# Rescheduling the second-norm row writes on the vector engine around the expert-choice top-k search

A Trainium2 kernel in raw Bass, reviewed for correctness before it was run.

## The reference

~~~python
import math
import jax, jax.numpy as jnp
from jax import lax
import numpy as np
D_MODEL = 1024
BATCH = 1
SEQ = 256
DEPTH = 1
DEC_BATCH = 1
DEC_SEQ = 512
PAST_LEN = 128
GLA_HEADS = 4
GLA_DK = 64
GLA_DV = 128
GLA_GATE_RANK = 16
GLA_TAU = 16.0
GLA_CHUNK = 64
DIFF_HEADS = 4
DIFF_DH = 64
DIFF_DV = 2 * DIFF_DH
Q_BLOCK = 128
ROPE_THETA = 10000.0
N_EXPERTS = 16
EC_FACTOR = 2
D_EXPERT = 2 * D_MODEL
RMS_EPS = 1e-6
GLA_QK = GLA_HEADS * GLA_DK
GLA_V = GLA_HEADS * GLA_DV
DIFF_QK = DIFF_HEADS * 2 * DIFF_DH
DIFF_V = DIFF_HEADS * DIFF_DV
MIX_WIDTH = GLA_V + DIFF_V
IN_SIZES = (GLA_QK, GLA_QK, GLA_V, GLA_V, GLA_GATE_RANK, GLA_GATE_RANK, DIFF_QK, DIFF_QK, DIFF_V)
IN_WIDTH = sum(IN_SIZES)
kernel_name = "hymba_gla_diffattn_ec_moe_encoder"
def rms_norm(x, gain):
    xf = x.astype(jnp.float32)
    y = xf * lax.rsqrt(jnp.mean(xf * xf, axis=-1, keepdims=True) + RMS_EPS)
    return y * gain.astype(jnp.float32)
def lambda_init(layer):
    return 0.8 - 0.6 * math.exp(-0.3 * layer)
def apply_rope(x):
    T, dh = x.shape[1], x.shape[-1]
    inv_freq = jnp.power(ROPE_THETA, -jnp.arange(0, dh, 2, dtype=jnp.float32) / dh)
    ang = jnp.arange(T, dtype=jnp.float32)[:, None] * inv_freq[None, :]
    cos = jnp.cos(ang)[None, :, None, None, :]
    sin = jnp.sin(ang)[None, :, None, None, :]
    x1, x2 = x[..., : dh // 2], x[..., dh // 2:]
    return jnp.concatenate([x1 * cos - x2 * sin, x2 * cos + x1 * sin], axis=-1)
def gla_chunked(q, k, v, log_a, strict):
    B, T, H, DK = q.shape
    DV = v.shape[-1]
    C = GLA_CHUNK
    N = T // C
    def blk(t):
        return t.reshape(B, N, C, H, t.shape[-1]).transpose(0, 3, 1, 2, 4).astype(jnp.float32)
    q, k, v, log_a = blk(q), blk(k), blk(v), blk(log_a)
    b = jnp.cumsum(log_a, axis=3)
    b_mid = b[:, :, :, C // 2 - 1: C // 2, :]
    b_last = b[:, :, :, C - 1: C, :]
    scores = jnp.einsum('bhncd,bhnsd->bhncs', q * jnp.exp(b - b_mid), k * jnp.exp(b_mid - b))
    idx = jnp.arange(C)
    mask = (idx[:, None] > idx[None, :]) if strict else (idx[:, None] >= idx[None, :])
    scores = jnp.where(mask, scores, 0.0)
    o_intra = jnp.einsum('bhncs,bhnse->bhnce', scores, v)
    u = jnp.einsum('bhncd,bhnce->nbhde', k * jnp.exp(b_last - b), v)
    decay = jnp.exp(b_last[:, :, :, 0, :]).transpose(2, 0, 1, 3)
    def step(s, inp):
        d, du = inp
        return d[..., None] * s + du, s
    s0 = jnp.zeros((B, H, DK, DV), jnp.float32)
    _, s_prev = lax.scan(step, s0, (decay, u))
    o_inter = jnp.einsum('bhncd,nbhde->bhnce', q * jnp.exp(b), s_prev)
    o = o_intra + o_inter
    return o.transpose(0, 2, 3, 1, 4).reshape(B, T, H, DV)
def gla_mixer(q, k, v, og, lr_f, lr_b, wg_f, bg_f, wg_b, bg_b, norm_g):
    B, T, _ = q.shape
    q = q.reshape(B, T, GLA_HEADS, GLA_DK).astype(jnp.float32) * (GLA_DK ** -0.5)
    k = k.reshape(B, T, GLA_HEADS, GLA_DK)
    v = v.reshape(B, T, GLA_HEADS, GLA_DV)
    z_f = (lr_f @ wg_f).astype(jnp.float32) + bg_f.astype(jnp.float32)
    z_b = (lr_b @ wg_b).astype(jnp.float32) + bg_b.astype(jnp.float32)
    la_f = (jax.nn.log_sigmoid(z_f) / GLA_TAU).reshape(B, T, GLA_HEADS, GLA_DK)
    la_b = (jax.nn.log_sigmoid(z_b) / GLA_TAU).reshape(B, T, GLA_HEADS, GLA_DK)
    o_f = gla_chunked(q, k, v, la_f, False)
    fl = lambda t: jnp.flip(t, axis=1)
    o_b = fl(gla_chunked(fl(q), fl(k), fl(v), fl(la_b), True))
    o = rms_norm(o_f + o_b, norm_g).reshape(B, T, GLA_V)
    return o * jax.nn.silu(og.astype(jnp.float32))
def diff_attention(q, k, v, qn_g, kn_g, lq1, lk1, lq2, lk2, norm_g, lam_init):
    B, T, _ = q.shape
    q = q.reshape(B, T, DIFF_HEADS, 2, DIFF_DH)
    k = k.reshape(B, T, DIFF_HEADS, 2, DIFF_DH)
    v = v.reshape(B, T, DIFF_HEADS, DIFF_DV).astype(jnp.float32)
    q = apply_rope(rms_norm(q, qn_g)) * (DIFF_DH ** -0.5)
    k = apply_rope(rms_norm(k, kn_g))
    f32 = jnp.float32
    lam = (jnp.exp(jnp.sum(lq1.astype(f32) * lk1.astype(f32)))
           - jnp.exp(jnp.sum(lq2.astype(f32) * lk2.astype(f32))) + lam_init)
    nb = T // Q_BLOCK
    qb = q.reshape(B, nb, Q_BLOCK, DIFF_HEADS, 2, DIFF_DH).transpose(1, 0, 2, 3, 4, 5)
    def block(qblk):
        s = jnp.einsum('bqhmd,bkhmd->bhmqk', qblk, k)
        p = jax.nn.softmax(s, axis=-1)
        w = p[:, :, 0] - lam * p[:, :, 1]
        return jnp.einsum('bhqk,bkhe->bqhe', w, v)
    o = lax.map(block, qb)
    o = o.transpose(1, 0, 2, 3, 4).reshape(B, T, DIFF_HEADS, DIFF_DV)
    o = rms_norm(o, norm_g) * (1.0 - lam_init)
    return o.reshape(B, T, DIFF_V)
def expert_choice_ffn(h, w_router, w_gate, w_up, w_down):
    B, T, D = h.shape
    n = B * T
    cap = max(1, EC_FACTOR * n // N_EXPERTS)
    xt = h.reshape(n, D)
    aff = jax.nn.softmax((xt @ w_router).astype(jnp.float32), axis=-1)
    gates, idx = lax.top_k(aff.T, cap)
    xe = xt[idx]
    a = jnp.einsum('ecd,edf->ecf', xe, w_gate)
    u = jnp.einsum('ecd,edf->ecf', xe, w_up)
    ye = jnp.einsum('ecf,efd->ecd', jax.nn.silu(a) * u, w_down).astype(jnp.float32)
    ye = ye * gates[..., None]
    out = jnp.zeros((n, D), jnp.float32).at[idx.reshape(-1)].add(ye.reshape(-1, D))
    return out.reshape(B, T, D)
def encoder_layer(x, layer, norm1_g, w_in, gla_wg_f, gla_bg_f, gla_wg_b, gla_bg_b, gla_norm_g,
                  qk_norm_q, qk_norm_k, lambda_q1, lambda_k1, lambda_q2, lambda_k2, diff_norm_g,
                  w_out, norm2_g, w_router, w_gate, w_up, w_down):
    dt = x.dtype
    h = rms_norm(x, norm1_g).astype(dt)
    proj = h @ w_in
    offs = [int(o) for o in np.cumsum(IN_SIZES)[:-1]]
    gq, gk, gv, gog, glr_f, glr_b, dq, dk, dv = jnp.split(proj, offs, axis=-1)
    a = gla_mixer(gq, gk, gv, gog, glr_f, glr_b, gla_wg_f, gla_bg_f, gla_wg_b, gla_bg_b, gla_norm_g)
    d = diff_attention(dq, dk, dv, qk_norm_q, qk_norm_k, lambda_q1, lambda_k1, lambda_q2,
                       lambda_k2, diff_norm_g, lambda_init(layer))
    mix = jnp.concatenate([a, d], axis=-1).astype(dt)
    x = x + (mix @ w_out).astype(dt)
    h2 = rms_norm(x, norm2_g).astype(dt)
    x = x + expert_choice_ffn(h2, w_router, w_gate, w_up, w_down).astype(dt)
    return x
def setup_inputs(seed: int = 0) -> dict:
    key = jax.random.key(seed)
    ks = jax.random.split(key, 24)
    f32 = jnp.float32
    nrm = lambda k, shape, scale: jax.random.normal(k, shape, f32) * scale
    gain = lambda k, n: 1.0 + 0.01 * jax.random.normal(k, (DEPTH, n), f32)
    return {
        "x_prompt": jax.random.normal(ks[0], (BATCH, SEQ, D_MODEL), f32),
        "x_sample": jax.random.normal(ks[1], (DEC_BATCH, DEC_SEQ, D_MODEL), f32),
        "norm1_g": gain(ks[2], D_MODEL),
        "w_in": nrm(ks[3], (DEPTH, D_MODEL, IN_WIDTH), D_MODEL ** -0.5),
        "gla_wg_f": nrm(ks[4], (DEPTH, GLA_GATE_RANK, GLA_QK), GLA_GATE_RANK ** -0.5),
        "gla_bg_f": nrm(ks[5], (DEPTH, GLA_QK), 0.1),
        "gla_wg_b": nrm(ks[6], (DEPTH, GLA_GATE_RANK, GLA_QK), GLA_GATE_RANK ** -0.5),
        "gla_bg_b": nrm(ks[7], (DEPTH, GLA_QK), 0.1),
        "gla_norm_g": gain(ks[8], GLA_DV),
        "qk_norm_q": gain(ks[9], DIFF_DH),
        "qk_norm_k": gain(ks[10], DIFF_DH),
        "lambda_q1": nrm(ks[11], (DEPTH, DIFF_DH), 0.1),
        "lambda_k1": nrm(ks[12], (DEPTH, DIFF_DH), 0.1),
        "lambda_q2": nrm(ks[13], (DEPTH, DIFF_DH), 0.1),
        "lambda_k2": nrm(ks[14], (DEPTH, DIFF_DH), 0.1),
        "diff_norm_g": gain(ks[15], DIFF_DV),
        "w_out": nrm(ks[16], (DEPTH, MIX_WIDTH, D_MODEL), MIX_WIDTH ** -0.5),
        "norm2_g": gain(ks[17], D_MODEL),
        "w_router": nrm(ks[18], (DEPTH, D_MODEL, N_EXPERTS), D_MODEL ** -0.5),
        "w_gate": nrm(ks[19], (DEPTH, N_EXPERTS, D_MODEL, D_EXPERT), D_MODEL ** -0.5),
        "w_up": nrm(ks[20], (DEPTH, N_EXPERTS, D_MODEL, D_EXPERT), D_MODEL ** -0.5),
        "w_down": nrm(ks[21], (DEPTH, N_EXPERTS, D_EXPERT, D_MODEL), D_EXPERT ** -0.5),
    }
def reference(x_prompt, x_sample, norm1_g, w_in, gla_wg_f, gla_bg_f, gla_wg_b, gla_bg_b,
              gla_norm_g, qk_norm_q, qk_norm_k, lambda_q1, lambda_k1, lambda_q2, lambda_k2,
              diff_norm_g, w_out, norm2_g, w_router, w_gate, w_up, w_down):
    y_prompt = x_prompt
    y_sample = x_sample
    for l in range(DEPTH):
        lw = (norm1_g[l], w_in[l], gla_wg_f[l], gla_bg_f[l], gla_wg_b[l], gla_bg_b[l],
              gla_norm_g[l], qk_norm_q[l], qk_norm_k[l], lambda_q1[l], lambda_k1[l],
              lambda_q2[l], lambda_k2[l], diff_norm_g[l], w_out[l], norm2_g[l],
              w_router[l], w_gate[l], w_up[l], w_down[l])
        y_prompt = encoder_layer(y_prompt, l, *lw)
        y_sample = encoder_layer(y_sample, l, *lw)
    return (y_prompt, y_sample)
_drawn_inputs = setup_inputs
def setup_inputs(seed=0):
    import zlib
    import numpy as np
    out = dict(_drawn_inputs(seed))
    spreads = {}
    factors = {'norm1_g': 3.751,
     'gla_bg_f': 3.957,
     'gla_bg_b': 3.818,
     'gla_norm_g': 28.106,
     'qk_norm_q': 5.307,
     'qk_norm_k': 6.133,
     'lambda_k2': 2.758,
     'diff_norm_g': 97.638,
     'norm2_g': 17.052}
    for name, (base, spread) in spreads.items():
        noise = np.random.default_rng([zlib.crc32(name.encode()), seed]).standard_normal(out[name].shape)
        drawn = base * np.exp(spread * noise) if base else spread * noise
        out[name] = __import__('jax').numpy.asarray(drawn.astype(out[name].dtype))
    for name, factor in factors.items():
        out[name] = (out[name] * factor).astype(out[name].dtype)
    return out
~~~

## The kernel before

This version passed the check below.

Parts that the change does not touch are left out, as marked.

~~~python
from contextlib import ExitStack
import numpy as np
import concourse.bass as bass
from concourse import mybir
from concourse.alu_op_type import AluOpType as ALU
ACT = mybir.ActivationFunctionType
F32 = mybir.dt.float32
F32R = mybir.dt.float32r
U32 = mybir.dt.uint32
AX_X = mybir.AxisListType.X
P = 128
D = 1024
KD = D // P
T_PROMPT, T_SAMPLE = 256, 512
TOK = T_PROMPT + T_SAMPLE
NT = TOK // P
GROUPS = ((0, 2), (2, 4))
HEADS = 4
DK, DV = 64, 128
RANK = 16
CHUNK = 64
NCH = TOK // CHUNK
SL = 512
C_QK, C_V, C_OG, C_LR = 0, 512, 1024, 1536
C_DQ, C_DK, C_DV = 1568, 2080, 2592
SLICES = (C_QK, C_V, C_DQ, C_OG, C_DK, C_DV)
FIRST = 2
BODY = 4 * NT
ORDER = (2, 3, 4, 5, 0, 1)
POS = {t: p for p, t in enumerate(ORDER)}
FILL = {1: [("unit", 0, 0)], 3: [("unit", 1, 0)],
# ... lines 32 to 37 left out
STEP = {x: i for i, xs in FILL.items() for x in xs}
HALF_LOWS = {8: (0,), 9: (1,), 10: (2,), 11: (3,), 12: (4,), 13: (5,), 14: (6,), 15: (7,)}
LAST_HALVES = ((0, 0), (0, 1), (1, 0), (1, 1))
LAST_BANK = {(0, 0): 4, (0, 1): 5, (1, 0): 6, (1, 1): 1}
EPS = 1e-6
TAU = 16.0
LAM_INIT = 0.2
NE = 16
FE = 2 * D
CAP_P, CAP_S = 2 * T_PROMPT // NE, 2 * T_SAMPLE // NE
CAP = CAP_P + CAP_S
FS = 512
NS = FE // FS
FC = FS // P
NQ = NE * NS
RAW = 8
CONV = 4
AHEAD = 3
TW = 2048
# ... lines 57 to 102 left out
def build(nc, a, y_prompt, y_sample, h2_prompt, h2_sample):
    ctx = ExitStack()
    with ctx:
        def sb(name, shape, dt=F32):
            return ctx.enter_context(nc.sbuf_tensor(name, shape, dt))
        def sem(name):
            return ctx.enter_context(nc.semaphore(name))
        ps = ctx.enter_context(nc.psum_tensor("ps", [P, 8, 512], F32))
# ... lines 111 to 130 left out
        Q = at("Q", 65536, [P, HEADS, TOK])
        K = at("K", 77824, [P, HEADS, TOK])
        V = at("V", 90112, [P, NT, SL])
        VD = at("VD", 77824, [P, NT, SL])
        QT = at("QT", 114688, [P, HEADS, TOK])
        KT = at("KT", 126976, [P, HEADS, TOK])
        OA = at("OA", 65536, [P, HEADS, NT, DV])
        OG = at("OG", 102400, [P, NT, SL])
        OD = at("OD", 90112, [P, NT, SL])
# ... lines 140 to 142 left out
        X = at("X", 139264, [P, NT, D])
# ... lines 144 to 187 left out
        XE = at("XE", 188416, [P, D])
        tabf = at("tabf", 208896, [P, 4 * CAP])
        GR = 96
# ... lines 191 to 264 left out
        UNITS = tile_plan()
        NCONST = 17
# ... lines 267 to 277 left out
        LR_COPIED = freed_count(unit_of("lr", 0, 1))
        n_free_a = sum(evacuated_by(k[0]) == "act" for k in UNITS)
        n_free_q = sum(evacuated_by(k[0]) == "scaled" for k in UNITS)
        TILES = weight_plan()
        NTI = len(TILES)
# ... lines 283 to 286 left out
        FILLED = [x for xs in FILL.values() for x in xs]
        HALVES = [x for x in FILLED if x[0] == "half"] + [("half", t, f) for t, f in LAST_HALVES]
        BANKS, EARLIER = [], []
# ... lines 290 to 321 left out
        ATT = [(g, h, t) for g in (1, 0) for t in range(GROUPS[g][1]) for h in range(HEADS)]
# ... lines 323 to 421 left out
        def _(pool):
# ... lines 423 to 433 left out
            def swap_halves(v):
# ... lines 435 to 438 left out
                B = tabs[:, 2 * s + 1, pos, :]
# ... lines 440 to 1243 left out
        def _(dve):
# ... lines 1245 to 1403 left out
                                      gains[:, m, :].unsqueeze(1).broadcast_to([P, 4, DK]),
                                      ALU.mult).then_inc(s_tab, 1)
            ch.mark(dve.tensor_tensor_reduce(lamv[:, 0, :], lamv[:, 0, :], lamv[:, 1, :], 1.0, 0.0,
                                             ALU.mult, ALU.add, nlam[:, 0:1]))
            dve.tensor_tensor_reduce(lamv[:, 2, :], lamv[:, 2, :], lamv[:, 3, :], 1.0, 0.0,
                                     ALU.mult, ALU.add, nlam[:, 1:2]).then_inc(s_lamd, 1)
            dve.tensor_scalar(ogc[:, 1:2], ogc[:, 1:2], 1.0 - LAM_INIT, None, ALU.mult).then_inc(s_ogc, 1)
            dve.wait_ge(s_lame, 1)
            ch.link(dve.tensor_tensor(nlam[:, 0:1], nlam[:, 3:4], nlam[:, 2:3], ALU.subtract))
            ch.mark(dve.tensor_scalar(nlam[:, 0:1], nlam[:, 0:1], -LAM_INIT, None, ALU.add))
            below_zero(0)
            sums(0)
            backward_sums(0)
            chunk_ends(0)
            query_factors(0)
            key_factors(0)
            low_parts(2)
            dve.wait_ge(s_zero, 1)
            dve.wait_ge(s_tab, 4)
            for i in range(BODY):
                h, t = i // NT, i % NT
                if i == 0:
                    mask(0, 0)
                    mask(0, 1)
                v = rotary(i)
                turning = t == NT - 1 and h + 1 < HEADS
                if turning:
                    low_parts(FIRST + h + 1)
                    mask(h + 1, 0)
                if v is not None:
                    sum_squares(v)
                if turning:
                    mask(h + 1, 1)
                if t == 3 and h + 1 < HEADS:
                    backward_sums(h + 1)
                if t == 4 and h + 1 < HEADS:
                    query_factors(h + 1)
                if v is not None:
                    inverse_roots(v)
                if t == 3 and h + 1 < HEADS:
                    chunk_ends(h + 1)
                if t == 4 and h + 1 < HEADS:
                    key_factors(h + 1)
                if rotary(i - 1) is not None:
                    cosine_half(rotary(i - 1))
                    rope_add(rotary(i - 1))
                if t == 1:
                    if h + 1 < HEADS:
                        below_zero(h + 1)
                    carry(h, 0)
                    carry(h, 1)
                if t == 2 and h + 1 < HEADS:
                    sums(h + 1)
                if i == 3 * NT + 2:
                    dve.wait_ge(s_u, 2 * HEADS)
                    for m in range(HEADS - 1):
                        gla_squares(m)
                if i == 3 * NT + 3:
                    dve.wait_ge(s_ogc, 1)
                    for k in range(KD):
                        wout_low_part(0, k)
            gla_squares(HEADS - 1)
            def newton(root, sums, work, n=DV):
                ch.link(dve.scalar_tensor_tensor(work, sums, n * EPS, root, ALU.add, ALU.mult))
                ch.link(dve.scalar_tensor_tensor(work, work, -0.5 / n, root, ALU.mult, ALU.mult))
                ch.link(dve.scalar_tensor_tensor(root, work, 1.5, root, ALU.add, ALU.mult))
            def gla_mixed(t):
                if t == ORDER[0]:
                    dve.wait_ge(s_ego, 1)
                for h in range(HEADS):
                    last = dve.scalar_tensor_tensor(OA[:, h, t, :], OA[:, h, t, :], roots[:, t, h:h + 1],
                                                    OG[:, t, h * DV:(h + 1) * DV], ALU.mult, ALU.mult)
                last.then_inc(s_mixa, 1)
            def gla_turned_low(t):
                dve.wait_ge(s_mha, POS[t] + 1)
                dve.tensor_tensor(MTl[:, t, :, :], ps[:, fill_bank(("turn", t, 0)), :]
                                  .rearrange("p (k c) -> p k c", k=4),
                                  MTh[:, :, t * P:(t + 1) * P].bitcast(F32), ALU.subtract).then_inc(s_mla, 1)
            def gla_half_added(x):
                _, t, f = x
                dve.wait_ge(s_opa, HALVES.index(x) + 1)
                dve.wait_ge(s_x[t], 32)
                dst = X[:, t, f * 512:(f + 1) * 512]
                dve.tensor_tensor(dst, dst, ps[:, fill_bank(x), :], ALU.add).then_inc(s_xa, 1)
            def diff_mixed(t):
                dve.wait_ge(s_rtd, POS[t] + 1)
                newton(roots[:, t, 4:8], hsums[:, t, 4:8], st[:, 168:172])
                rows = OD[:, t, :].rearrange("p (h c) -> p h c", h=HEADS)
                dve.tensor_tensor(rows, rows, roots[:, t, 4:8].unsqueeze(2).broadcast_to([P, HEADS, DV]),
                                  ALU.mult).then_inc(s_mix, 1)
            def diff_low(t):
                dve.wait_ge(s_mta, POS[t] + 1)
                dve.tensor_tensor(MTl[:, t, :, :], ps[:, turn_bank(t), :].rearrange("p (k c) -> p k c", k=4),
                                  MTh[:, :, t * P:(t + 1) * P].bitcast(F32), ALU.subtract).then_inc(s_mtd, 1)
            def diff_half_added(v, f):
                dve.wait_ge(s_op, 2 * POS[v] + f + 1)
                dve.wait_ge(s_x[v], 32)
                x = X[:, v, f * 512:(f + 1) * 512]
                dve.tensor_tensor(x, x, ps[:, diff_bank(v, f), :], ALU.add).then_inc(s_x1, 1)
            def beside(i):
                if i == 1:
                    dve.wait_ge(s_rga, 1)
                    newton(gla_root, gla_sums, st[:, 168:192].rearrange("p (t m) -> p t m", t=NT))
                for x in FILL.get(i - 1, ()):
                    if x[0] == "dturn":
                        diff_low(x[1])
                for x in FILL.get(i + 2, ()):
                    if x[0] == "turn":
                        gla_mixed(x[1])
                for x in FILL.get(i, ()):
                    if x[0] == "turn":
                        gla_turned_low(x[1])
                    elif x[0] == "half":
                        gla_half_added(x)
                    elif x[0] == "dhalf":
                        diff_half_added(x[1], x[2])
                for k in HALF_LOWS.get(i, ()):
                    wout_low_part(1, k)
                if i == 13:
                    dve.wait_ge(s_wr, 32)
                    dve.tensor_tensor(wr[:], wr[:], gcol[:].unsqueeze(2).broadcast_to([P, KD, NE]), ALU.mult)\
                        .then_inc(s_wrg, 1)
                if i in (10, 14, 17, 21):
                    diff_mixed(ORDER[(i - 9) // 4])
            for i in range(len(ATT) + 2):
                if i < len(ATT):
                    n = GROUPS[ATT[i][0]][1] * P
                    b = 2 * (i % 2)
                    dve.wait_ge(s_s, i + 1)
                    if i >= 2:
                        dve.wait_ge(s_p, 2 * (i - 1))
                    dve.tensor_reduce(st[:, 56 + b:58 + b], ps[:, b:b + 2, 0:n], AX_X, ALU.max, negate=True)\
                        .then_inc(s_mx, 1)
                if 1 <= i <= len(ATT):
                    v = i - 1
                    b = 2 * (v % 2)
                    dve.wait_ge(s_p, 2 * v + 2)
                    if v >= 2:
                        dve.wait_ge(s_w, v - 1)
                    ch.link(dve.reciprocal(st[:, 160 + b:162 + b], st[:, 60 + b:62 + b]))
                    dve.tensor_tensor(st[:, 164 + b:165 + b], st[:, 161 + b:162 + b], nlam[:, 0:1],
                                      ALU.mult).then_inc(s_c, 1)
                if i >= 2:
                    v = i - 2
                    n = GROUPS[ATT[v][0]][1] * P
                    b = 2 * (v % 2)
                    dve.wait_ge(s_cm, v + 1)
                    dve.scalar_tensor_tensor(wmix[v % 2][:, 0:n], prob[v % 3][:, 0, 0:n],
                                             st[:, 160 + b:161 + b], wmix[v % 2][:, 0:n],
                                             ALU.mult, ALU.add).then_inc(s_w, 1)
                beside(i)
            roots2 = st[:, 32:32 + NT]
            def rows_normed(v):
                p = POS[v]
                r = roots2[:, root_place(v):root_place(v) + 1]
                if p < 4:
                    dve.wait_ge(s_rt2, p + 1)
                    ch.link(dve.reciprocal(r, st[:, 16 + v:17 + v]))
                if p == 0:
                    dve.wait_ge(s_late, 16)
                if p >= 2:
                    dve.wait_ge(s_h2w[p % 2], 16 * (p // 2))
                dve.scalar_tensor_tensor(hn[:, p % 2, :], X[:, v, :], r, gnorm2[:],
                                         ALU.mult, ALU.mult).then_inc(s_hn2, 1)
            def root_refined(v):
                dve.wait_ge(s_rt2, POS[v] + 1)
                newton(roots2[:, root_place(v):root_place(v) + 1], st[:, v:v + 1], st[:, 168:169], D)
            dve.memset(afft[:], 0.0).then_inc(s_clear, 1)
            dve.memset(tabf[:, 128:256], 0.0).then_inc(s_clear, 1)
            def h2_copied(v):
                p = POS[v]
                dve.wait_ge(s_tr2, 2 * p + 2)
                if p >= 2:
                    dve.wait_ge(s_lg, p - 1)
                dve.tensor_copy(h2T[p % 2][:, 4:8, :], ps[:, 3, :].rearrange("p (k c) -> p k c", k=4)).then_inc(s_h2d, 1)
            logit = ps[:, 7, 0:6 * 32].rearrange("p (j g e) -> p j g e", j=2, g=3)
            root_of = roots2.rearrange("p (j g) -> p j g", j=2)
            stat_of = st[:, 24:24 + NT].rearrange("p (j g) -> p j g", j=2)
            def affinity_shifted(part, lg, root, stat, n):
                shape = list(part.shape)
                ch.link(dve.tensor_tensor(part, lg, root.broadcast_to(shape), ALU.mult))
                ch.link(dve.tensor_reduce(stat, part, AX_X, ALU.max))
                dve.tensor_tensor(part, part, stat.unsqueeze(len(shape) - 1).broadcast_to(shape), ALU.subtract)\
                    .then_inc(s_lmx, 1)
            def affinity_scaled(part, stat, n):
                shape = list(part.shape)
                dve.wait_ge(s_lex, n)
                ch.link(dve.tensor_reduce(stat, part, AX_X, ALU.add))
                ch.link(dve.reciprocal(stat, stat))
                dve.tensor_tensor(part, part, stat.unsqueeze(len(shape) - 1).broadcast_to(shape), ALU.mult)\
                    .then_inc(s_aff, 1)
            h2_copied(2)
            gla_turned_low(1)
            diff_mixed(0)
            h2_copied(3)
            rows_normed(2)
            h2_copied(4)
            rows_normed(3)
            h2_copied(5)
            diff_mixed(1)
            rows_normed(4)
            rows_normed(5)
            sample = afft[:, :, 0:2, 0:NE]
            dve.wait_ge(s_clear, 2)
            dve.wait_ge(s_lg, 4)
            affinity_shifted(sample, logit[:, :, 0:2, 0:NE], root_of[:, :, 0:2].unsqueeze(3), stat_of[:, :, 0:2], 1)
            diff_low(0)
            affinity_scaled(sample, stat_of[:, :, 0:2], 1)
            def top_eight(rows, c, values, n, more):
                dve.max(topv[rows, c:c + 8], values).then_inc(s_top, 1)
                dve.wait_ge(s_top, n)
                ch.link(dve.max_index(topi[rows, c:c + 8], topv[rows, c:c + 8], values))
                if more:
                    ch.link(dve.match_replace(aff[rows, :], topv[rows, c:c + 8], values, -1.0))
            both = slice(0, CAP_S)
            dve.wait_ge(s_afT, 1)
            for c in range(0, CAP_S, 8):
                top_eight(both, c, ps[both, 7, 2 * P:4 * P] if c == 0 else aff[both, :], c // 8 + 1, c + 8 < CAP_S)
                if c == 8:
                    diff_low(1)
                elif c == 16:
                    diff_half_added(0, 0)
                elif c == 24:
                    diff_half_added(0, 1)
                elif c == 40:
                    diff_half_added(1, 0)
                elif c == 48:
                    diff_half_added(1, 1)
                    root_refined(0)
                    h2_copied(1)
            ch.mark(dve.tensor_copy(idxr[0:NE, :], topi[0:NE, :]))
            dve.tensor_copy(idxr[32:32 + NE, :], topi[32:32 + NE, ::-1]).then_inc(s_cand, 1)
            root_refined(1)
            prompt = afft[:, :, 2, 0:NE]
            dve.wait_ge(s_lg, NT)
            affinity_shifted(prompt, logit[:, :, 2, 0:NE], root_of[:, :, 2].unsqueeze(2), stat_of[:, :, 2], 2)
            affinity_scaled(prompt, stat_of[:, :, 2], 2)
            first, second = slice(0, NE), slice(32, 32 + NE)
            val, idx = cand[:, 0:CAP_S], cand[:, CAP_S:2 * CAP_S]
            n = CAP_S
            dve.wait_ge(s_topT, 1)
            ch.link(dve.tensor_copy(cand[0:n, :], ps[0:n, 3, 0:P]))
            ch.mark(dve.tensor_tensor(take[0:n, :], val[0:n, first], val[0:n, second], ALU.is_ge))
            ch.link(dve.scalar_tensor_tensor(shift[0:n, :], idx[0:n, first], -float(2 * P), idx[0:n, second],
                                             ALU.add, ALU.subtract))
            ch.link(dve.tensor_tensor(shift[0:n, :], shift[0:n, :], take[0:n, :], ALU.mult))
            dve.scalar_tensor_tensor(sidx[0:n, :], idx[0:n, second], float(2 * P), shift[0:n, :],
                                     ALU.add, ALU.add).then_inc(s_route, 1)
            ch.mark(dve.tensor_tensor(gate[0:n, 0:NE], val[0:n, first], val[0:n, second], ALU.max))
            rows_normed(0)
            rows_normed(1)
            rest = slice(CAP_S, GR)
            dve.wait_ge(s_afT, 2)
            for c in range(0, CAP_P, 8):
                top_eight(rest, c, ps[rest, 2, 0:2 * P] if c == 0 else aff[rest, :], CAP_S // 8 + c // 8 + 1, c + 8 < CAP_P)
            dve.transpose(pidx[0:CAP_P, :], topi[rest, 0:CAP_P]).then_inc(s_route, 1)
            dve.transpose(gate[rest, :], topv[rest, 0:CAP_P]).then_inc(s_tables, 1)
            def split(n):
                dve.wait_ge(s_wh, n + 1)
                dve.tensor_tensor(wl[:, n % CONV, :], raw[:, n % RAW, :], wh[:, n % CONV, :].bitcast(F32),
                                  ALU.subtract).then_inc(s_wl, 1)
            def xt_copy(e, half):
                dve.wait_ge(s_xth, 2 * e + (half + 1))
                dve.tensor_tensor(XTl[e % 2][:, 4 * half:4 * half + 4, 0:CAP],
                                  ps[:, rows_bank(e, half), 0:4 * CAP].rearrange("p (k c) -> p k c", k=4),
                                  XTh[e % 2][:, 4 * half:4 * half + 4, 0:CAP].bitcast(F32), ALU.subtract).then_inc(s_xtl, 1)
            def turned(q):
                dve.wait_ge(s_gth, q + 1)
                dve.tensor_tensor(gTl[act_buffer(q)][:, :, 0:CAP], ps[:, 6, 0:FC * CAP].rearrange("p (f c) -> p f c", f=FC),
                                  gTh[act_buffer(q)][:, :, 0:CAP].bitcast(F32), ALU.subtract).then_inc(s_gtl, 1)
            dve.wait_ge(s_issued, 1)
            split(0)
            xt_copy(0, 0)
            xt_copy(0, 1)
            for n in range(1, AHEAD):
                split(n)
            for n in range(NTI):
                kind, q, part_ = TILES[n]
                if part_ == 0 and kind == "u" and q >= 1:
                    turned(q - 1)
                if part_ == 0 and q // NS + 1 < NE and (kind, q % NS) in (("u", 1), ("d", 0)):
                    xt_copy(q // NS + 1, 0 if kind == "u" else 1)
                if n >= 1 and TILES[n - 1][0] == "u" and TILES[n - 1][2] == 1:
                    qq = TILES[n - 1][1]
                    dve.wait_ge(s_silu, qq + 1)
                    dve.tensor_tensor(hid[0:CAP], hid[0:CAP], ps[0:CAP, 2 + qq % 2, :], ALU.mult)\
                        .then_inc(s_hid, 1)
                if n == place["d", NQ - 2, 1]:
                    turned(NQ - 1)
                if n + AHEAD < NTI:
                    split(n + AHEAD)
            e = NE - 1
            dve.wait_ge(*tile_used("d", NQ - 1))
            dve.wait_ge(s_add, 32 * (e - 1))
            dve.tensor_scalar(Ys[e % 2][0:CAP_S, 512:D], ps[0:CAP_S, 5, :], gate[0:CAP_S, e:e + 1], None, ALU.mult)\
                .then_inc(s_ylast, 1)
_INPUTS = ("x_prompt", "x_sample", "norm1_g", "w_in", "gla_wg_f", "gla_bg_f", "gla_wg_b", "gla_bg_b",
           "gla_norm_g", "qk_norm_q", "qk_norm_k", "lambda_q1", "lambda_k1", "lambda_q2", "lambda_k2",
           "diff_norm_g", "w_out", "norm2_g", "w_router", "w_gate", "w_up", "w_down")
def shape_constants():
    f = np.float32
    inv = np.power(f(10000.0), -np.arange(0, DK, 2, dtype=f) / f(DK)).astype(f)
    ang = np.arange(T_SAMPLE, dtype=f)[:, None] * inv[None, :]
    cos, sin = np.cos(ang).astype(f), np.sin(ang).astype(f)
    A = np.concatenate([cos, cos], 1).reshape(4, P, DK).transpose(1, 0, 2)
    B = np.concatenate([-sin, sin], 1).reshape(4, P, DK).transpose(1, 0, 2)
    sc = f(DK ** -0.5)
    rot = np.stack([A * sc, B * sc, A, B], 1).reshape(P, -1)
    scan = np.ones((P, TOK), f)
    scan[:DK, ::CHUNK] = 0
    scan[DK:, CHUNK - 1::CHUNK] = 0
    key, qry = np.arange(P)[:, None], np.arange(P)[None, :]
    same = (key // CHUNK) == (qry // CHUNK)
    mask = np.concatenate([same & (qry >= key), same & (qry < key)], 1).astype(np.uint32)
    return {"ident": np.eye(P, dtype=f), "rot": np.ascontiguousarray(rot), "scan_mask": scan,
            "pair_mask": mask}
def kernel(**inputs):
    import concourse.bacc as bacc
    from concourse.bass_utils import run_bass_kernel_spmd
    nc = bacc.Bacc("TRN2", target_bir_lowering=False, num_devices=1, dynamic_dma_scratch_size=4096)
    arrays, aps = {}, {}
    data = {n: np.ascontiguousarray(inputs[n]) for n in _INPUTS}
    data.update(shape_constants())
    for name, x in data.items():
        arrays[f"in_{name}"] = x
        aps[name] = nc.dram_tensor(f"in_{name}", x.shape, mybir.dt.from_np(x.dtype), kind="ExternalInput").ap()
    y_prompt = nc.dram_tensor("y_prompt", (1, T_PROMPT, D), F32, kind="ExternalOutput").ap()
    y_sample = nc.dram_tensor("y_sample", (1, T_SAMPLE, D), F32, kind="ExternalOutput").ap()
    h2_prompt = nc.dram_tensor("h2_prompt_rows", (T_PROMPT, D), F32, kind="Internal").ap()
    h2_sample = nc.dram_tensor("h2_sample_rows", (T_SAMPLE, D), F32, kind="Internal").ap()
    build(nc, aps, y_prompt, y_sample, h2_prompt, h2_sample)
    r = run_bass_kernel_spmd(nc, [arrays], core_ids=[0])
    return r.results[0]["y_prompt"], r.results[0]["y_sample"]
~~~

## The change

The change spreads the normalised-row products for the second RMS norm across the vector engine's routing phase. Tiles 4 and 5 move from before the sample affinities into the sample top-eight loop, so the router softmax and the top-k search start sooner. Prompt tiles 0 and 1 move up to just after their roots are refined, so their rows reach DRAM earlier for the gather. The order of tiles through the two `hn` buffers is kept.

~~~diff
--- before.py
+++ after.py
@@ -1600,10 +1600,8 @@
             h2_copied(4)
             rows_normed(3)
             h2_copied(5)
             diff_mixed(1)
-            rows_normed(4)
-            rows_normed(5)
             sample = afft[:, :, 0:2, 0:NE]
             dve.wait_ge(s_clear, 2)
             dve.wait_ge(s_lg, 4)
             affinity_shifted(sample, logit[:, :, 0:2, 0:NE], root_of[:, :, 0:2].unsqueeze(3), stat_of[:, :, 0:2], 1)
@@ -1619,22 +1617,26 @@
             dve.wait_ge(s_afT, 1)
             for c in range(0, CAP_S, 8):
                 top_eight(both, c, ps[both, 7, 2 * P:4 * P] if c == 0 else aff[both, :], c // 8 + 1, c + 8 < CAP_S)
                 if c == 8:
+                    rows_normed(4)
                     diff_low(1)
                 elif c == 16:
                     diff_half_added(0, 0)
                 elif c == 24:
                     diff_half_added(0, 1)
+                    rows_normed(5)
                 elif c == 40:
                     diff_half_added(1, 0)
                 elif c == 48:
                     diff_half_added(1, 1)
                     root_refined(0)
+                    rows_normed(0)
                     h2_copied(1)
             ch.mark(dve.tensor_copy(idxr[0:NE, :], topi[0:NE, :]))
             dve.tensor_copy(idxr[32:32 + NE, :], topi[32:32 + NE, ::-1]).then_inc(s_cand, 1)
             root_refined(1)
+            rows_normed(1)
             prompt = afft[:, :, 2, 0:NE]
             dve.wait_ge(s_lg, NT)
             affinity_shifted(prompt, logit[:, :, 2, 0:NE], root_of[:, :, 2].unsqueeze(2), stat_of[:, :, 2], 2)
             affinity_scaled(prompt, stat_of[:, :, 2], 2)
@@ -1649,10 +1651,8 @@
             ch.link(dve.tensor_tensor(shift[0:n, :], shift[0:n, :], take[0:n, :], ALU.mult))
             dve.scalar_tensor_tensor(sidx[0:n, :], idx[0:n, second], float(2 * P), shift[0:n, :],
                                      ALU.add, ALU.add).then_inc(s_route, 1)
             ch.mark(dve.tensor_tensor(gate[0:n, 0:NE], val[0:n, first], val[0:n, second], ALU.max))
-            rows_normed(0)
-            rows_normed(1)
             rest = slice(CAP_S, GR)
             dve.wait_ge(s_afT, 2)
             for c in range(0, CAP_P, 8):
                 top_eight(rest, c, ps[rest, 2, 0:2 * P] if c == 0 else aff[rest, :], CAP_S // 8 + c // 8 + 1, c + 8 < CAP_P)
~~~

## The check

The check is the build for the chip, then a run in the instruction-level simulator with its race detector on. The run must end, and the outputs must be finite and agree with the reference within bounds. The ways it can end:

A. it passes
B. a data race: two accesses to the same memory (SBUF, PSUM or DRAM) that nothing orders, a PSUM bank conflict among them
C. a semaphore race: a wait that different increments can meet, or an increment or clear that is not ordered with a wait and can change what the wait sees
D. deadlock or hang: instructions wait on each other for ever, whether the build finds the cycle, the simulator stops, or the run times out
E. NaN or inf turns up in an output or on the way
F. wrong values: finite, but they differ from the reference by more than the check allows
G. a read of memory that was never written or still holds another tile's data, or an access out of bounds
H. the build refuses the kernel: no space, an operand or instruction that the hardware rules do not allow, or a check of the builder such as low-precision accumulation
I. the chip stops the program with an error

## The review, before the run

**Order of `hn` and `s_hn2`.** The calls still run 2, 3, 4, 5, 0, 1, so `POS` runs 0 to 5. Each call increments `s_hn2` once, six in all.

Buffer reuse is guarded by `dve.wait_ge(s_h2w[p % 2], 16 * (p // 2))`. Tiles 4 and 5 wait for 16 and tiles 0 and 1 wait for 32. These counts match one earlier write per buffer per step. Safe.

**Rows of X.** Tile 0 is normalised at `c == 48`, after `diff_half_added(0, 0)` at 16, `diff_half_added(0, 1)` at 24 and `root_refined(0)`. Tile 1 follows `diff_half_added(1, 1)` and `root_refined(1)`. Each `newton` ends in `ch.link`, so the root is complete before it is used as a pointer scalar. Safe.

**Deadlock.** `rows_normed(4)` now runs after `affinity_scaled(sample, ...)`, which waits on `s_lex`. A hang would need the issuer of the h2 writes to block on `s_hn2 >= 3` ahead of the sample exponentials. That program is not shown, so a small risk remains. `rows_normed(0)` needs only the write of tile 4, whose `s_hn2` increment comes at `c == 8`.

**PSUM and top-k.** The moved calls touch no PSUM. `top_eight` uses `topv`, `topi` and `aff`, which do not overlap `hn`, `X` or the roots as named. The links around `match_replace` are unchanged.

**Roots: least trusted.** `rows_normed` does two jobs. For `p < 4` it also creates the root: `ch.link(dve.reciprocal(r, st[:, 16 + v:17 + v]))`, with `r` a column of `roots2 = st[:, 32:32 + NT]`. For tiles 2 to 5 this is the only visible writer. `root_refined` is called only for tiles 0 and 1.

The router logits come from un-normalised rows, so the root is applied afterwards. The call is `affinity_shifted(sample, logit[:, :, 0:2, 0:NE], root_of[:, :, 0:2].unsqueeze(3), ...)`. It reads 2 × 2 = 4 root columns, one for each sample tile. The matching `dve.wait_ge(s_lg, 4)` confirms that all four tiles are consumed there. The prompt roots are the separate `[:, :, 2]`.

In the old order all four `rows_normed` calls preceded this read. In the new order only tiles 2 and 3 do. The reciprocals for tiles 4 and 5 run at `c == 8` and `c == 24`, after `affinity_scaled` and after the search has begun. Nothing recomputes the sample affinities later.

So 256 of the 512 sample tokens are scaled by whatever those two columns held before. No semaphore detects this: reader and later writer are on one engine in program order, and the reader is a `ch.link`, so it is waited for before the later write. It is not a concurrent race.

**What the columns hold.** `st` is a shared scratch for statistics, and its early use is not shown. If the first norm left its roots there, they are finite and near 1, since x has unit variance. The correct second root is far smaller. The factors 28.1 (`gla_norm_g`) and 97.6 (`diff_norm_g`) put the mixed residual's RMS at tens, so the right root is around 1/75.

The logits would then be tens of times too large. The softmax would become nearly one-hot, and gates between 0.1 and 0.9 would collapse to 0 or 1. Selections would change too. Expert outputs are large (`norm2_g` is scaled by 17), so the error would be far outside a tolerance. A zeroed column would instead give uniform affinities and also be wrong.

If the columns were never written, this would be a read of memory that was never written, outcome G. The spacing of 0, 16 and 32 for sum, square root and reciprocal suggests scratch that the first norm shares, so stale finite values seem likelier.

**Shapes, space and dtypes.** Unchanged, since instructions are only reordered.

A 2%, B 4%, C 1%, D 5%, E 23%, F 57%, G 7%, H 0%, I 1%.

Forecast: F.

## The result

The version gave wrong values.

~~~text
output 0 (1, 256, 1024): relative error 1.843e-05 (under 2e-2 is asked for); farthest at (0, 64, 657): -239.38522338867188 for -239.3047637939453
output 1 (1, 512, 1024): relative error 1.488e-01 (under 2e-2 is asked for); farthest at (0, 402, 768): -564.5391845703125 for 44.71525955200195
~~~

## The repair

A later version passed the same check. Against the failing version:

~~~diff
--- before.py
+++ after.py
@@ -1547,24 +1547,24 @@
                     v = i - 2
                     n = GROUPS[ATT[v][0]][1] * P
                     b = 2 * (v % 2)
                     dve.wait_ge(s_cm, v + 1)
                     dve.scalar_tensor_tensor(wmix[v % 2][:, 0:n], prob[v % 3][:, 0, 0:n],
                                              st[:, 160 + b:161 + b], wmix[v % 2][:, 0:n],
                                              ALU.mult, ALU.add).then_inc(s_w, 1)
                 beside(i)
             roots2 = st[:, 32:32 + NT]
+            def root_inverted(v):
+                dve.wait_ge(s_rt2, POS[v] + 1)
+                ch.link(dve.reciprocal(roots2[:, root_place(v):root_place(v) + 1], st[:, 16 + v:17 + v]))
             def rows_normed(v):
                 p = POS[v]
                 r = roots2[:, root_place(v):root_place(v) + 1]
-                if p < 4:
-                    dve.wait_ge(s_rt2, p + 1)
-                    ch.link(dve.reciprocal(r, st[:, 16 + v:17 + v]))
                 if p == 0:
                     dve.wait_ge(s_late, 16)
                 if p >= 2:
                     dve.wait_ge(s_h2w[p % 2], 16 * (p // 2))
                 dve.scalar_tensor_tensor(hn[:, p % 2, :], X[:, v, :], r, gnorm2[:],
                                          ALU.mult, ALU.mult).then_inc(s_hn2, 1)
             def root_refined(v):
                 dve.wait_ge(s_rt2, POS[v] + 1)
                 newton(roots2[:, root_place(v):root_place(v) + 1], st[:, v:v + 1], st[:, 168:169], D)
@@ -1590,22 +1590,26 @@
                 dve.wait_ge(s_lex, n)
                 ch.link(dve.tensor_reduce(stat, part, AX_X, ALU.add))
                 ch.link(dve.reciprocal(stat, stat))
                 dve.tensor_tensor(part, part, stat.unsqueeze(len(shape) - 1).broadcast_to(shape), ALU.mult)\
                     .then_inc(s_aff, 1)
             h2_copied(2)
             gla_turned_low(1)
             diff_mixed(0)
             h2_copied(3)
+            root_inverted(2)
             rows_normed(2)
             h2_copied(4)
+            root_inverted(3)
             rows_normed(3)
             h2_copied(5)
+            root_inverted(4)
+            root_inverted(5)
             diff_mixed(1)
             sample = afft[:, :, 0:2, 0:NE]
             dve.wait_ge(s_clear, 2)
             dve.wait_ge(s_lg, 4)
             affinity_shifted(sample, logit[:, :, 0:2, 0:NE], root_of[:, :, 0:2].unsqueeze(3), stat_of[:, :, 0:2], 1)
             diff_low(0)
             affinity_scaled(sample, stat_of[:, :, 0:2], 1)
             def top_eight(rows, c, values, n, more):
                 dve.max(topv[rows, c:c + 8], values).then_inc(s_top, 1)
~~~

## Which parts matter

Each of these was run through the same check:

- only the part of the repair at lines 1556 to 1556 (from `def rows_normed(v):`) of the failing version: gave wrong values, as before
- only the part of the repair at lines 1559 to 1561 (from `if p < 4:`) of the failing version: gave wrong values, as before
- the repair without its part at lines 1559 to 1561 (from `if p < 4:`) of the failing version: passed the check
- the repair without its part at lines 1599 to 1603 (from `rows_normed(2)`) of the failing version: gave wrong values, as before

## Why

**The fault.** In the failing version `rows_normed(v)` does two jobs. It writes the normalised rows into `hn`, and for `p < 4` it first makes the tile's root: `ch.link(dve.reciprocal(r, st[:, 16 + v:17 + v]))`. With `ORDER = (2, 3, 4, 5, 0, 1)`, tiles 2 to 5 have `POS` 0 to 3. The reciprocals for all four sample tiles therefore live inside this function.

The roots have a second reader. `affinity_shifted(sample, logit[:, :, 0:2, 0:NE], root_of[:, :, 0:2].unsqueeze(3), ...)` multiplies the router logits by four columns of `roots2`. Before the change, `rows_normed(2)` to `rows_normed(5)` all preceded it.

After the change the order on the vector engine is as follows:
- Tiles 2 and 3 get their reciprocals.
- `affinity_shifted` reads all four columns, and `affinity_scaled` finishes the softmax.
- `rows_normed(4)` runs at `c == 8` and `rows_normed(5)` at `c == 24`, the second and fourth trips of the sample search.

Tiles 4 and 5, 256 of the 512 sample tokens, thus get logits scaled by whatever their columns held earlier. Their `hn` rows are still right, because the reciprocal precedes that product. The error enters through the affinities, and from them reaches the gates and the selection. Top-k ranks all 512 tokens per expert, so tokens of tiles 2 and 3 can be displaced too.

**The message.** Output 0 is within bounds at 1.843e-05. The prompt roots are refined before the prompt affinities, and they are not reached by the move. Output 1 fails at 1.488e-01. Its farthest token, 402, is in sample block 402 // 128 = 3, which is tile 5, one of the two affected.

**The repair.** `root_inverted` takes the wait on `s_rt2` and the reciprocal out of `rows_normed`. The calls `root_inverted(4)` and `root_inverted(5)` stand before `affinity_shifted`, so all four columns are written before they are read. This restores the lost dependency and is a real cure. The moved `rows_normed` calls for tiles 4, 5, 0 and 1 stay where the change put them, so the `hn` rescheduling passed the same check.

**What the part runs decide.**
- The definition alone (line 1556) gave wrong values.
- Removing `if p < 4:` alone (lines 1559 to 1561) gave wrong values.
- The repair without the calls at lines 1599 to 1603 gave wrong values.
- The repair without the removal passed. That removal is tidying: the reciprocal would be computed a second time from the same input.

The definition together with the calls is therefore enough. Keeping the old `if` and adding only `root_inverted(4)` and `root_inverted(5)` should also do, but that was not run. `root_inverted(2)` and `root_inverted(3)` look needed only once the `if` is gone.

**Not settled.** What the two columns held is not shown, and neither is the body of `root_place`. The finite result fits stale finite data there. How far each affinity was off cannot be told from the two error figures.

## On a chip

The same harm would be expected on a chip: wrong sample gates and selections, with no error raised. The code puts the read ahead of the write on one engine, and the Trainium skill's page "DVE: scalar operands, raw-bit mode, write accounting and state across instructions" calls that engine's queue one in-order queue. The exact wrong numbers would depend on what the columns last held; no chip run is shown.

## The review in hindsight

The forecast was right in letter and in cause. The deciding step was the remark "`rows_normed` does two jobs", followed by finding the other reader of `roots2`, `affinity_shifted`. Counting 2 × 2 = 4 columns in `root_of[:, :, 0:2]` against only two reciprocals left ahead of the read closed the case. The review also saw that reader and later writer are on one engine in program order, and judged that this was not a concurrent race.

It called the `hn` order and the `s_h2w` waits safe. The passing repair, which keeps the moved calls, agrees.

The weaker part is the story of what the stale columns hold. The claim that the logits would be "tens of times too large" and the softmax "nearly one-hot" rests on a guess about scratch whose early use is not shown. The result confirms finite wrong values but not that magnitude. For columns never written, the chance belonged on G, not in the 23% left on E.

## What to carry to other kernels

Before moving a helper call, list everything it writes, and find every reader of each value, not only the readers of its main output. A helper that also creates a shared scalar pins its first call ahead of all users of that scalar. When reader and writer share one in-order engine, a swapped order need not appear as a race: here the race detector was on and only the comparison with the reference failed. Splitting the side product into its own helper, as the repair does, lets the heavy part move without taking the shared scalar with it; the heavy part must still follow the scalar's completed write and keep its own waits and buffer order.
